# A change to a kernel

A Trainium2 kernel in Tile for eight cores. Each change is traced through the code before it is run; then its result is given, and at the end why.

## The inputs

From the reference program:

~~~python
D_MODEL = 1024
BATCH = 1
SEQ = 1024
DEPTH = 1
CHUNK = 64
LEFT_CHUNKS = 8
BAND = LEFT_CHUNKS + 1
N_MEM = 256
D_MIX = D_MODEL
ATT_HEADS = 8
ATT_HEAD_DIM = 64
D_ATT = ATT_HEADS * ATT_HEAD_DIM
CONV_GROUPS = 8
CONV_GROUP_DIM = 64
D_CONV = CONV_GROUPS * CONV_GROUP_DIM
CONV_W = 3
MAX_REL = 256
N_REL = 2 * MAX_REL + 1
D_IN_PROJ = 3 * D_ATT + 3 * D_CONV
X_HEADS = 4
X_HEAD_DIM = 128
D_X = X_HEADS * X_HEAD_DIM
N_EXPERTS = 32
TOP_K = 4
D_FF = D_MODEL
SWIGLU_LIMIT = 7.0
SWIGLU_ALPHA = 1.702
EXPERT_BLOCK = 128
EPS = 1e-6
NEG_INF = -1e30
kernel_name = "hybrid_chunk_attn_shortconv_memxattn_moe"
_drawn_inputs = setup_float32
def setup_float32(seed: int = 0) -> dict:
    key = jax.random.key(0)
    ks = jax.random.split(key, 26)
    f32 = jnp.float32
    def nrm(k, shape, scale):
        return jax.random.normal(k, shape, f32) * scale
    def gain(k, shape):
        return 1.0 + 0.1 * jax.random.normal(k, shape, f32)
    L = DEPTH
    return {
        "x": nrm(ks[0], (BATCH, SEQ, D_MODEL), 1.0),
        "mem": nrm(ks[1], (BATCH, N_MEM, D_MODEL), 1.0),
        "norm_mix_g": gain(ks[2], (L, D_MODEL)),
        "w_in": nrm(ks[3], (L, D_MODEL, D_IN_PROJ), D_MODEL ** -0.5),
        "q_norm_g": gain(ks[4], (L, ATT_HEAD_DIM)),
        "k_norm_g": gain(ks[5], (L, ATT_HEAD_DIM)),
        "rel_bias": nrm(ks[6], (L, ATT_HEADS, N_REL), 0.5),
        "conv_w": nrm(ks[7], (L, CONV_W, D_CONV), 0.5),
        "out_norm_a_g": gain(ks[8], (L, D_ATT)),
        "out_norm_b_g": gain(ks[9], (L, D_CONV)),
        "w_out": nrm(ks[10], (L, D_MIX, D_MODEL), D_MIX ** -0.5),
        "norm_xattn_g": gain(ks[11], (L, D_MODEL)),
        "norm_mem_g": gain(ks[12], (L, D_MODEL)),
        "w_xq": nrm(ks[13], (L, D_MODEL, D_X), D_MODEL ** -0.5),
        "w_xkv": nrm(ks[14], (L, D_MODEL, 2 * D_X), D_MODEL ** -0.5),
        "xq_norm_g": gain(ks[15], (L, X_HEAD_DIM)),
        "xk_norm_g": gain(ks[16], (L, X_HEAD_DIM)),
        "w_xo": nrm(ks[17], (L, D_X, D_MODEL), D_X ** -0.5),
        "norm_ffn_g": gain(ks[18], (L, D_MODEL)),
        "w_router": nrm(ks[19], (L, D_MODEL, N_EXPERTS), D_MODEL ** -0.5),
        "b_router": nrm(ks[20], (L, N_EXPERTS), 0.01),
        "w_gate_up": nrm(ks[21], (L, N_EXPERTS, D_MODEL, 2 * D_FF), D_MODEL ** -0.5),
        "b_gate_up": nrm(ks[22], (L, N_EXPERTS, 2 * D_FF), 0.02),
        "w_down": nrm(ks[23], (L, N_EXPERTS, D_FF, D_MODEL), D_FF ** -0.5),
        "b_down": nrm(ks[24], (L, N_EXPERTS, D_MODEL), 0.02),
    }
def setup_float32(seed=0):
    import zlib
    import numpy as np
    out = dict(_drawn_inputs(seed))
    spreads = {}
    factors = {'b_gate_up': 6.836, 'b_down': 7.877}
    for name, (base, spread) in spreads.items():
        noise = np.random.default_rng([zlib.crc32(name.encode()), seed]).standard_normal(out[name].shape)
        drawn = base * np.exp(spread * noise) if base else spread * noise
        out[name] = __import__('jax').numpy.asarray(drawn.astype(out[name].dtype))
    for name, factor in factors.items():
        out[name] = (out[name] * factor).astype(out[name].dtype)
    return out
def setup_inputs():
    return {k: jnp.asarray(v).astype(jnp.bfloat16) for k, v in setup_float32(0).items()}
~~~

## The kernel

This version passes the check below.

~~~python
import concourse.bass as bass
from concourse import mybir
BF = mybir.dt.bfloat16
F32 = mybir.dt.float32
H = mybir.dt.float16
I32 = mybir.dt.int32
U32 = mybir.dt.uint32
ALL = ("core_a", "core_b", "hbm")
A = mybir.AluOpType
AF = mybir.ActivationFunctionType
AX = mybir.AxisListType
GROUPS = [list(range(8))]
EPS = 1e-6
C = 256
NE = 4
def input_shard_spec():
    return {
        "x": (None, ALL, None),
        "rel_bias": (None, ALL, None),
        "conv_w": (None, None, ALL),
        "w_xkv": (None, None, ALL),
        "w_gate_up": (None, ALL, None, None),
        "b_gate_up": (None, ALL, None),
        "w_down": (None, ALL, None, None),
        "b_down": (None, ALL, None),
    }
def kernel(tc, ins, outs):
    nc = tc.nc
    V, S, PE, G = nc.vector, nc.scalar, nc.tensor, nc.gpsimd
    out = outs[0]
    mem = ins["mem"][0]
    from contextlib import ExitStack
    stack = ExitStack()
    top = stack.enter_context(tc.sbuf_pool(name="top", bufs=1))
    wpool = stack.enter_context(tc.sbuf_pool(name="wpool", bufs=1))
    dr = stack.enter_context(tc.tile_pool(name="dr", bufs=1, space=bass.MemoryType.DRAM))
    p1 = ExitStack()
    a = p1.enter_context(tc.sbuf_pool(name="a", bufs=1))
    b2 = p1.enter_context(tc.sbuf_pool(name="b2", bufs=2))
    ps = p1.enter_context(tc.psum_pool(name="ps", bufs=2))
    R2 = 10
    S.add_instruction(mybir.InstLoadActFuncSet(act_func_set_id=6, name=nc.get_next_instruction_name(), engine=mybir.EngineType.Activation))
    x_own = a.tile([128, 1024], BF, name="x_own")
    nc.sync.dma_start(out=x_own[:], in_=ins["x"][0])
    ms_t = []
    for i in range(2):
        t = b2.tile([128, 1024], BF, name=f"mem{i}", tag="r2", bufs=R2)
        nc.scalar.dma_start(out=t[:], in_=mem[i * 128:(i + 1) * 128, :])
        ms_t.append(t)
    pid = nc.sync.partition_id()
    w_in_b = a.tile([128, 8, 384], BF, name="w_in_b", tag="w8")
    wi = ins["w_in"][0]
    for slot, g in enumerate((0, 1, 2, 4, 3, 5)):
        nc.sync.dma_start(out=w_in_b[:, :, slot * 64:(slot + 1) * 64],
                          in_=wi[:, bass.ds(pid * 64 + g * 512, 64)].rearrange("(p k) c -> p k c", p=128))
    w_xkv_b = b2.tile([128, 8, 128], BF, name="w_xkv_b", tag="r2", bufs=R2)
    nc.scalar.dma_start(out=w_xkv_b[:], in_=ins["w_xkv"][0].rearrange("(p k) c -> p k c", p=128))
    gm_b = a.tile([128, 2, 8], BF, name="gm_b")
    for i, nm in enumerate(("norm_mix_g", "norm_mem_g")):
        nc.scalar.dma_start(out=gm_b[:, i, :], in_=ins[nm][0].rearrange("(p k) -> p k", p=128))
    ones_f = top.tile([128, 128], F32, name="ones_f")
    V.memset(ones_f[:], 1.0)
    ident = top.tile([128, 128], BF, name="ident")
    ident_h = top.tile([128, 128], H, name="ident_h")
    G.affine_select(out=ident_h[:], in_=ones_f[:], pattern=[[-1, 128]], compare_op=A.is_equal, fill=0.0, base=0, channel_multiplier=1)
    G.tensor_copy(ident[:], ident_h[:])
    epst = top.tile([128, 1], F32, name="epst")
    V.memset(epst[:], EPS)
    def rstd(pool, src, scale, name, shape, eps=None, dt=F32, bufs=2):
        t = pool.tile(shape, F32, name=name + "_ln", tag="rs_ln" + str(shape), bufs=1)
        r = pool.tile(shape, dt, name=name + "_rs", tag="rs_rs" + str(shape) + str(dt), bufs=bufs)
        S.activation(t[:], src, AF.Ln, bias=(epst if eps is None else eps)[0:shape[0], :], scale=scale)
        S.activation(r[:], t[:], AF.Exp, scale=-0.5)
        return r
    def transpose_to(dst, src_t, evac, tag="tp"):
        tp = ps.tile([128, 8, 128], H, name="tp", tag="tp")
        for k in range(8):
            PE.transpose(tp[:, k, :], src_t[:, k::8], ident_h[:])
        evac(dst, tp)
    junk = a.tile([128, 1024], H, name="junk")
    hT2 = [a.tile([128, 8, 4, 128], H, name=f"hT{i}", tag=f"hTh{i}") for i in range(2)]
    hTo = b2.tile([128, 8, 128], H, name="hTo", tag="r2", bufs=R2)
    ss = a.tile([128, 2], F32, name="ss")
    S.activation(junk[:, 0:512], x_own[:, 0:512], AF.Square, accum_out=ss[:, 0:1])
    V.scalar_tensor_tensor(junk[:, 512:1024], x_own[:, 512:1024], 1.0, x_own[:, 512:1024], A.mult, A.mult, accum_out=ss[:, 1:2])
    ssum = a.tile([128, 1], F32, name="ssum")
    V.tensor_tensor(ssum[:], ss[:, 0:1], ss[:, 1:2], A.add)
    rx = rstd(b2, ssum[:], 1.0 / 1024, "rx", [128, 1])
    xn = b2.tile([128, 1024], H, name="xn", tag="r2", bufs=R2)
    V.tensor_scalar(xn[:], x_own[:], rx[:], None, A.mult)
    for i in range(2):
        tp = ps.tile([128, 8, 128], H, name="tp", tag="tp")
        for k in range(4):
            PE.transpose(tp[:, k, :], xn[:, 4 * i + k::8], ident_h[:])
        (V.tensor_copy if i == 0 else S.copy)(hTo[:, 4 * i:4 * i + 4, :], tp[:, 0:4, :])
    with tc.collective(replica_groups=GROUPS, shared_outs=[hT2[0][:], hT2[1][:]], sems=2) as cc:
        for i in range(2):
            inc = cc.remote_dma_broadcast_einops(hT2[i][:], hTo[:, 4 * i:4 * i + 4, :], remote_sem=cc.sems[i], repeat="R p k f -> S p R k f")
            cc.wait_inc(cc.sems[i], inc, acquire=[hT2[i][:]])
    anti = top.tile([128, 128], BF, name="anti")
    G.affine_select(out=anti[:], in_=ones_f[:], pattern=[[1, 128]], compare_op=A.is_equal, fill=0.0, base=-127, channel_multiplier=1)
    ustrict = top.tile([128, 128], BF, name="ustrict")
    G.affine_select(out=ustrict[:], in_=ones_f[:], pattern=[[1, 128]], compare_op=A.is_gt, fill=0.0, base=0, channel_multiplier=-1)
    ones_bf = top.tile([128, 128], BF, name="ones_bf")
    V.memset(ones_bf[:], 1.0)
    ones128 = top.tile([128, 128], BF, name="ones128")
    V.memset(ones128[:], 1.0 / 128)
    blk64 = top.tile([128, 128], BF, name="blk64")
    V.memset(blk64[:], 0.0)
    V.memset(blk64[0:64, 0:64], 1.0 / 64)
    V.memset(blk64[64:128, 64:128], 1.0 / 64)
    blk512 = top.tile([128, 128], BF, name="blk512")
    V.memset(blk512[:], 0.0)
    V.memset(blk512[0:64, 0:64], 1.0 / 512)
    V.memset(blk512[64:128, 64:128], 1.0 / 512)
    epsy = top.tile([128, 1], F32, name="epsy")
    V.memset(epsy[0:64, :], EPS)
    V.memset(epsy[64:128, :], EPS / 4096)
    iota_c = top.tile([128, C], F32, name="iota_c")
    G.iota(iota_c[:], [[1, C]], base=0, channel_multiplier=0, allow_small_or_imprecise_dtypes=True)
    iota_b = top.tile([128, C], BF, name="iota_b")
    G.tensor_copy(iota_b[:], iota_c[:])
    trash = top.tile([128, 2], F32, name="trash")
    G.iota(trash[:], [[128, 2]], base=1024, channel_multiplier=1, allow_small_or_imprecise_dtypes=True)
    info = top.tile([128, 8, NE, 5], BF, name="info")
    G.iota(info[:, :, :, 0], [[0, 8], [0, NE]], base=0, channel_multiplier=1, allow_small_or_imprecise_dtypes=True)
    G.iota(info[:, :, :, 1], [[128, 8], [0, NE]], base=0, channel_multiplier=0, allow_small_or_imprecise_dtypes=True)
    V.memset(info[:, :, :, 2], 1.0)
    scan01 = top.tile([128, NE, 8], F32, name="scan01")
    V.memset(scan01[:], 1.0)
    V.memset(scan01[:, :, 0:1], 0.0)
    def scale_rows(eng, dst, w, g, n):
        for k in range(n):
            eng.tensor_scalar(dst[:, k, :], w[:, k, :], g[:, k:k + 1], None, A.mult)
    ext = nc.dram_tensor("ext_bias", [768], BF)
    nc.sync.dma_start(out=ext[:][0:384].rearrange("(o n) -> o n", o=1), in_=ins["rel_bias"][0][:, 129:513])
    with nc.allow_non_contiguous_dma(reason="tiny"):
        nc.sync.dma_start(out=ext[:][384:768].rearrange("(o n u) -> o n u", o=1, u=1), in_=bass.AP(ins["rel_bias"], 512, [[1, 1], [0, 384], [1, 1]]))
    bias = a.tile([128, 5, 128], BF, name="bias")
    for j in range(5):
        nc.sync.dma_start(out=bias[:, j, :], in_=bass.AP(ext, 512 - 128 * j, [[1, 128], [1, 128]]))
    par_b = a.tile([128, 24], BF, name="par_b")
    V.memset(par_b[:], 0.0)
    with nc.allow_non_contiguous_dma(reason="tiny"):
        nc.sync.dma_start(out=par_b[0:64, 16:17], in_=ins["q_norm_g"][0].rearrange("(p o) -> p o", o=1))
        nc.sync.dma_start(out=par_b[64:128, 16:17], in_=ins["k_norm_g"][0].rearrange("(p o) -> p o", o=1))
        nc.sync.dma_start(out=par_b[64:128, 19:22], in_=ins["conv_w"][0].rearrange("w c -> c w"))
        nc.sync.dma_start(out=par_b[:, 17:18], in_=ins["xq_norm_g"][0].rearrange("(p o) -> p o", o=1))
        nc.sync.dma_start(out=par_b[:, 18:19], in_=ins["xk_norm_g"][0].rearrange("(p o) -> p o", o=1))
        nc.sync.dma_start(out=par_b[0:64, 8:16], in_=ins["out_norm_a_g"][0].rearrange("(r p) -> p r", p=64))
        nc.sync.dma_start(out=par_b[64:128, 8:16], in_=ins["out_norm_b_g"][0].rearrange("(r p) -> p r", p=64))
    par = a.tile([128, 24], F32, name="par")
    g_x, g_o, gqk, gxf, cw = par[:, 0:8], par[:, 8:16], par[:, 16:17], par[:, 17:19], par[:, 19:22]
    bguf = top.tile([128, NE, 16], F32, name="bguf")
    def after(dst, src):
        G.tensor_copy(dst, src)
    w_xq_b = a.tile([128, 8, 512], BF, name="w_xq_b", tag="w8")
    wo = ins["w_out"][0].rearrange("(h r p) n -> h p r n", h=2, p=64)
    w_xo = a.tile([128, 4, 1024], BF, name="w_xo", tag="w8b")
    x3 = top.tile([128, 1024], F32, name="x3")
    h3 = top.tile([128, 1024], H, name="h3")
    bdn = top.tile([128, NE, 8], BF, name="bdn")
    NQ = 4
    CW = 1024 // NQ
    zbufs = [dr.tile([1280, CW], BF, name=f"zbuf{i}") for i in range(NQ)]
    hbuf = dr.tile([1024, 1024], H, name="hbuf")
    zero = a.tile([128, 512], BF, name="zero")
    G.memset(zero[:], 0.0)
    wgu_t, wdn_t = [None] * NE, [None] * NE
    def after_act(dst, src):
        S.copy(dst, src)
    def load_gu(e, pool, tag, gate=None, after=after):
        wg = pool.tile([128, 8, 2048], BF, name=f"wgu{e}", tag=tag)
        if gate is not None:
            for k in range(8):
                after(wg[0:1, k, 0:1], gate)
        src = ins["w_gate_up"][0, e].rearrange("(p k) n -> p k n", p=128)
        for k in range(8):
            nc.sync.dma_start(out=wg[:, k, :], in_=src[:, k, :])
        wgu_t[e] = wg
        return wg
    def load_dn(e, pool, tag, gate=None, after=after):
        wd = pool.tile([128, 8, 1024], BF, name=f"wdn{e}", tag=tag)
        if gate is not None:
            for k in range(0, 8, 2):
                after(wd[0:1, k, 0:1], gate)
        src = ins["w_down"][0, e].rearrange("(p k) n -> p k n", p=128)
        for k in range(0, 8, 2):
            nc.sync.dma_start(out=wd[:, k:k + 2, :], in_=src[:, k:k + 2, :])
        wdn_t[e] = wd
        return wd
    gz = a.tile([128, 1], F32, name="gz")
    V.tensor_scalar(gz[:], hTo[:, 7, 0:1], 0.0, None, A.mult)
    gm = a.tile([128, 2, 8], F32, name="gm")
    V.tensor_scalar(gm[:].rearrange("p i k -> p (i k)"), gm_b[:].rearrange("p i k -> p (i k)"), gz[:], None, A.add)
    g_mix, g_mem = gm[:, 0, :], gm[:, 1, :]
    w_in = a.tile([128, 8, 384], H, name="w_in")
    w_xkv = a.tile([128, 8, 128], H, name="w_xkv")
    scale_rows(V, w_xkv, w_xkv_b, g_mem, 8)
    scale_rows(V, w_in, w_in_b, g_mix, 8)
    mss = a.tile([128, 2], F32, name="mss")
    for i in range(2):
        S.activation(junk[:], ms_t[i][:], AF.Square, bias=gz[:], accum_out=mss[:, i:i + 1])
    mrs = rstd(b2, mss[:], 1.0 / 1024, "rm", [128, 2])
    hmT = [b2.tile([128, 8, 128], H, name=f"hmT{i}", tag="r2", bufs=R2) for i in range(2)]
    kvp = ps.tile([128, 2, 128], F32, name="kvp", tag="mm")
    for i in range(2):
        hm = b2.tile([128, 1024], H, name="hm", tag="r2", bufs=R2)
        V.tensor_scalar(hm[:], ms_t[i][:], mrs[:, i:i + 1], None, A.mult)
        transpose_to(hmT[i][:], hm, lambda d, t: V.tensor_copy(d, t[:]))
        for k in range(8):
            PE.matmul(kvp[:, i, :], lhsT=w_xkv[:, k, :], rhs=hmT[i][:, k, :], start=k == 0, stop=k == 7)
    kvm = a.tile([128, 256], H, name="kvm")
    V.tensor_copy(kvm[:], kvp[:].rearrange("p i m -> p (i m)"))
    kva = a.tile([128, 8, 256], H, name="kva")
    with tc.collective(replica_groups=GROUPS, shared_outs=[kva[:]], sems=1) as cc:
        inc = cc.remote_dma_broadcast_einops(kva[:], kvm[:], remote_sem=cc.sems[0], repeat="R p f -> S p R f")
        cc.wait_inc(cc.sems[0], inc, acquire=[kva[:]])
    gate1 = hT2[1][0:1, 0, 0, 0:1]
    G.dma_start(out=bguf[:], in_=ins["b_gate_up"][0].rearrange("e (p c) -> p e c", p=128))
    after_act(w_xq_b[0:1, 0, 0:1], gate1)
    after_act(w_xo[0:1, 0, 0:1], gate1)
    nc.sync.dma_start(out=w_xq_b[:], in_=ins["w_xq"][0].rearrange("(p k) c -> p k c", p=128))
    nc.sync.dma_start(out=w_xo[:], in_=ins["w_xo"][0].rearrange("(h p) n -> p h n", p=128))
    g_ffn = a.tile([128, 1024], BF, name="g_ffn")
    after_act(g_ffn[0:1, 0:1], gate1)
    g_xb = a.tile([128, 1024], BF, name="g_xb")
    after_act(g_xb[0:1, 0:1], gate1)
    nc.sync.dma_start(out=g_xb[:], in_=bass.AP(ins["norm_xattn_g"], 0, [[0, 128], [1, 1024]]))
    nc.sync.dma_start(out=g_ffn[:], in_=bass.AP(ins["norm_ffn_g"], 0, [[0, 128], [1, 1024]]))
    w_r = a.tile([128, 8, 32], BF, name="w_r")
    nc.sync.dma_start(out=w_r[:], in_=ins["w_router"][0].rearrange("(p k) c -> p k c", p=128))
    b_r = a.tile([128, 32], BF, name="b_r")
    nc.sync.dma_start(out=b_r[:], in_=bass.AP(ins["b_router"], 0, [[0, 128], [1, 32]]))
    gk = a.tile([128, 1], F32, name="gk")
    V.tensor_scalar(gk[:], hT2[1][:, 0, 0, 0:1], 0.0, None, A.mult)
    V.tensor_scalar(par[:], par_b[:], gk[:], None, A.add)
    qn = b2.tile([128, 1024], H, name="qn", tag="r2", bufs=R2)
    kn = b2.tile([128, 1024], H, name="kn", tag="r2", bufs=R2)
    G.memset(qn[64:128, :], 0.0)
    G.memset(kn[64:128, :], 0.0)
    vcg = b2.tile([128, 1024], H, name="vcg", tag="r2", bufs=R2)
    bgs = b2.tile([128, 1024], H, name="bgs", tag="r2", bufs=R2)
    u = a.tile([128, 1026], H, name="u")
    G.memset(u[0:64, :], 0.0)
    G.memset(u[64:128, 0:2], 0.0)
    cdiag = a.tile([128, 3, 128], H, name="cdiag")
    for w in range(3):
        G.tensor_scalar(cdiag[:, w, :], ident_h[:], cw[:, w:w + 1], None, A.mult)
    vtok = b2.tile([128, 8, 128], H, name="vtok", tag="r2", bufs=R2)
    G.memset(vtok[:, :, 64:128], 1.0)
    yT = a.tile([128, 1024], H, name="yT")
    AB = [ps.tile([128, 2, 512], F32, name="AB", tag="big") for _ in range(2)]
    Cc = [ps.tile([128, 512], F32, name="Cc", tag="mm") for _ in range(2)]
    def proj(kh, hf):
        for m, dst in ((0, AB[hf][:, 0, :]), (2, Cc[hf][:]), (1, AB[hf][:, 1, :])):
            for k in range(4):
                PE.matmul(dst, lhsT=w_in[:, 4 * kh + k, m * 128:(m + 1) * 128], rhs=hT2[kh][:, 4 * hf:4 * hf + 4, k, :], start=kh == 0 and k == 0, stop=kh == 1 and k == 3, skip_group_check=True)
    proj(0, 0)
    proj(0, 1)
    V.tensor_scalar(gqk[0:64, :], gqk[0:64, :], 0.125, None, A.mult)
    for hf in range(2):
        cs = slice(hf * 512, hf * 512 + 512)
        proj(1, hf)
        sq = b2.tile([128, 512], BF, name="sq", tag="sq")
        S.activation(sq[:], AB[hf][:, 0, :], AF.Square)
        V.tensor_copy(bgs[64:128, cs], Cc[hf][0:64, :])
        V.tensor_copy(vcg[:, cs], AB[hf][:, 1, :])
        V.scalar_tensor_tensor(u[64:128, 2 + hf * 512:514 + hf * 512], Cc[hf][64:128, :], 1.0 / 64, vcg[64:128, cs], A.mult, A.mult)
        msq = ps.tile([128, 512], F32, name="msq", tag="tp" if hf == 0 else "mm")
        PE.matmul(msq[:], lhsT=blk64[:], rhs=sq[:], start=True, stop=True)
        r = rstd(b2, msq[:], 1.0, "rqk", [128, 512], bufs=1)
        V.scalar_tensor_tensor(qn[0:64, cs], AB[hf][0:64, 0, :], gqk[0:64, :], r[0:64, :], A.mult, A.mult)
        V.scalar_tensor_tensor(kn[0:64, cs], AB[hf][64:128, 0, :], gqk[64:128, :], r[64:128, :], A.mult, A.mult)
        tp = ps.tile([128, 8, 128], H, name="tpv", tag="tp")
        for i in range(4):
            tb = 4 * hf + i
            PE.transpose(tp[:, i, :], vcg[:, tb * 128:(tb + 1) * 128], ident_h[:])
        V.tensor_copy(vtok[:, 4 * hf:4 * hf + 4, 0:64], tp[:, 0:4, 0:64])
    V.memset(bias[0:64, 4, 0:64], -1e30)
    V.memset(bias[64:128, 0, 64:128], -1e30)
    w_out = []
    for n in range(2):
        t = a.tile([128, 8, 512], BF, name=f"w_out{n}", tag=f"hTh{n}")
        after(t[0:1, 0, 0:1], w_xq_b[0:1, 0, 0:1])
        after(t[64:65, 0, 0:1], w_xq_b[64:65, 0, 0:1])
        for q in range(2):
            nc.sync.dma_start(out=t[64 * q:64 * q + 64, :, :], in_=wo[q][:, :, n * 512:(n + 1) * 512])
        w_out.append(t)
    load_gu(0, wpool, "wguA", w_out[1][0:1, 0, 0:1])
    hi = slice(64, 128)
    for b in range(8):
        nk = min(b, 4) + 1
        j0 = 5 - nk
        sp = ps.tile([128, 8, 128], F32, name="sp", tag="big")
        q_b = qn[:, b * 128:(b + 1) * 128]
        for j in range(j0, 5):
            first = j == j0 or j == 4
            PE.matmul(sp[:, j, :], lhsT=bias[:, j, :], rhs=anti[:], start=first, stop=False, skip_group_check=True)
        if nk > 1:
            kb = (b - nk + 1) * 128
            PE.matmul(sp[:, j0:4, :], lhsT=q_b, rhs=kn[:, kb:b * 128], start=False, stop=True, skip_group_check=True)
        PE.matmul(sp[:, 4, :], lhsT=q_b, rhs=kn[:, b * 128:(b + 1) * 128], start=False, stop=True, skip_group_check=True)
        negm = b2.tile([128, 1], F32, name="negm", tag="negm", bufs=3)
        V.tensor_reduce(negm[:], sp[:, j0:5, :].rearrange("p j k -> p (j k)"), AX.X, A.max, negate=True)
        pt = b2.tile([128, 5, 128], H, name="pt", tag="pt", bufs=3)
        S.activation(pt[:, j0:5, :].rearrange("p j k -> p (j k)"), sp[:, j0:5, :].rearrange("p j k -> p (j k)"), AF.Exp, bias=negm[:])
        tp = ps.tile([128, 8, 128], H, name="tpp", tag="tp")
        for j in range(j0, 5):
            PE.transpose(tp[:, j, :], pt[:, j, :], ident_h[:])
        pT = b2.tile([128, 5, 128], H, name="pT", tag="pT")
        V.tensor_copy(pT[:, j0:5, :], tp[:, j0:5, :])
        yp = ps.tile([128, 128], F32, name="yp", tag="mm")
        for j in range(j0, 5):
            PE.matmul(yp[:], lhsT=vtok[:, b - 4 + j, :], rhs=pT[:, j, :], start=j == j0, stop=j == 4)
        ld = b2.tile([64, 128], F32, name="ld", tag="ld")
        S.activation(ld[:], yp[64:128, :], AF.Ln)
        S.activation(ld[:], ld[:], AF.Exp, scale=-1.0)
        V.tensor_tensor(yT[0:64, b * 128:(b + 1) * 128], yp[0:64, :], ld[:], A.mult)
        if b == 0:
            for hf in range(2):
                cvp = ps.tile([128, 512], F32, name="cvp", tag="mm")
                for w in range(3):
                    PE.matmul(cvp[:], lhsT=cdiag[:, w, :], rhs=u[:, hf * 512 + w:hf * 512 + w + 512], start=w == 0, stop=w == 2)
                V.tensor_tensor(yT[hi, hf * 512:hf * 512 + 512], cvp[hi, :], bgs[hi, hf * 512:hf * 512 + 512], A.mult)
    Y = a.tile([128, 8, 128], H, name="Y")
    with tc.collective(replica_groups=GROUPS, shared_outs=[Y[:]], sems=1) as cc:
        inc = cc.remote_dma_broadcast_einops(Y[:], yT[:].rearrange("p (s t) -> p s t", s=8), remote_sem=cc.sems[0], rearrange="R p S t -> S p R t")
        cc.wait_inc(cc.sems[0], inc, acquire=[Y[:]])
    gx = a.tile([128, 1], F32, name="gx")
    V.tensor_scalar(gx[:], gxf[:, 0:1], gxf[:, 1:2], 128.0 ** -0.5, A.mult, A.mult)
    ksq = b2.tile([128, 4, 256], BF, name="ksq", tag="r2", bufs=R2)
    S.activation(ksq[:], kva[:, 0:4, :], AF.Square)
    knx = a.tile([128, 4, 256], H, name="knx")
    for i in range(2):
        kms = ps.tile([128, 512], F32, name="kms", tag="mm")
        PE.matmul(kms[:], lhsT=ones128[:], rhs=ksq[:, 2 * i:2 * i + 2, :], start=True, stop=True)
        r = rstd(b2, kms[:], 1.0, "rk", [128, 512], bufs=1)
        V.scalar_tensor_tensor(knx[:, 2 * i:2 * i + 2, :].rearrange("p h m -> p (h m)"), kva[:, 2 * i:2 * i + 2, :].rearrange("p h m -> p (h m)"), gx[:], r[:], A.mult, A.mult)
    vx = a.tile([128, 8, 128], H, name="vx")
    tp = ps.tile([128, 8, 128], H, name="tpx", tag="tp")
    for hh in range(4):
        for i in range(2):
            PE.transpose(tp[:, hh * 2 + i, :], kva[:, 4 + hh, i * 128:(i + 1) * 128], ident_h[:])
    V.tensor_copy(vx[:], tp[:])
    ysq = b2.tile([128, 8, 128], BF, name="ysq", tag="r2", bufs=R2)
    V.tensor_tensor(ysq[:, 0:4, :], Y[:, 0:4, :], Y[:, 0:4, :], A.mult)
    S.activation(ysq[:, 4:8, :], Y[:, 4:8, :], AF.Square)
    gateY = Y[0:1, 0, 0:1]
    load_gu(1, wpool, "wguB", gateY)
    load_dn(0, wpool, "wdnA", gateY)
    G.tensor_scalar(zero[0:1, 0:1], gateY, 0.0, None, A.mult)
    after(bdn[0:1, 0, 0:1], gateY)
    with nc.allow_non_contiguous_dma(reason="tiny"):
        nc.sync.dma_start(out=bdn[:], in_=ins["b_down"][0].rearrange("e (m p) -> p e m", p=128))
    for i in range(NQ):
        nc.sync.dma_start(out=zbufs[i][:].rearrange("(k p) n -> p k n", p=128), in_=zero[:, 0:CW].unsqueeze(1).to_broadcast([128, 10, CW]))
    yms = ps.tile([128, 128], F32, name="yms", tag="mm")
    for rr in range(8):
        PE.matmul(yms[:], lhsT=blk512[:], rhs=ysq[:, rr, :], start=rr == 0, stop=rr == 7)
    ry = rstd(b2, yms[:], 1.0, "ry", [128, 128], epsy, dt=F32)
    Yn = b2.tile([128, 8, 128], H, name="Yn", tag="r2", bufs=R2)
    mix = ps.tile([128, 2, 512], F32, name="mix", tag="big")
    for rr in range(8):
        V.scalar_tensor_tensor(Yn[:, rr, :], Y[:, rr, :], g_o[:, rr:rr + 1], ry[:], A.mult, A.mult)
    for n in range(2):
        for rr in range(8):
            PE.matmul(mix[:, n, :], lhsT=Yn[:, rr, :], rhs=w_out[n][:, rr, :], start=rr == 0, stop=rr == 7)
    x2 = b2.tile([128, 1024], F32, name="x2", tag="r4", bufs=1)
    xg32 = b2.tile([128, 1024], F32, name="xg32", tag="xg32", bufs=1)
    def norm_rows(res, nm, prev, gain, dst):
        s1 = b2.tile([128, 2], F32, name=nm + "s2", tag="nrs2")
        for n in range(2):
            h = slice(n * 512, (n + 1) * 512)
            V.tensor_tensor(prev[0][:, h], res[:, n, :], prev[1][:, h], A.add)
            S.activation(junk[:, h], prev[0][:, h], AF.Square, accum_out=s1[:, n:n + 1])
        st = b2.tile([128, 1], F32, name=nm + "s", tag="nrs")
        V.tensor_tensor(xg32[:, 0:512], prev[0][:, 0:512], gain[:, 0:512], A.mult)
        V.tensor_tensor(st[:], s1[:, 0:1], s1[:, 1:2], A.add)
        r = rstd(b2, st[:], 1.0 / 1024, nm, [128, 1])
        V.tensor_tensor(xg32[:, 512:1024], prev[0][:, 512:1024], gain[:, 512:1024], A.mult)
        V.tensor_scalar(dst[:, 0:512], xg32[:, 0:512], r[:], None, A.mult)
        S.activation(dst[:, 512:1024], xg32[:, 512:1024], AF.Copy, scale=r[:])
    h2 = b2.tile([128, 1024], H, name="h2", tag="r2", bufs=R2)
    norm_rows(mix, "r2", (x2, x_own), g_xb, h2)
    h2T = b2.tile([128, 8, 128], H, name="h2T", tag="r2", bufs=R2)
    def split_copy(d, t):
        V.tensor_copy(d[:, 0:4, :], t[:, 0:4, :])
        S.copy(d[:, 4:8, :], t[:, 4:8, :])
    transpose_to(h2T, h2, split_copy)
    xqp = ps.tile([128, 512], F32, name="xqp", tag="mm")
    for k in range(8):
        PE.matmul(xqp[:], lhsT=h2T[:, k, :], rhs=w_xq_b[:, k, :], start=k == 0, stop=k == 7)
    qsq = a.tile([128, 4], F32, name="qsq")
    qx = a.tile([128, 4, 128], H, name="qx")
    xq4 = xqp[:].rearrange("p (h d) -> p h d", h=4)
    V.tensor_copy(qx[:, 0:2, :], xq4[:, 0:2, :])
    S.copy(qx[:, 2:4, :], xq4[:, 2:4, :])
    for hh in range(4):
        S.activation(junk[:, hh * 128:(hh + 1) * 128], xqp[:, hh * 128:(hh + 1) * 128], AF.Square, accum_out=qsq[:, hh:hh + 1])
    rq = rstd(b2, qsq[:], 1.0 / 128, "rq", [128, 4])
    tp = ps.tile([128, 8, 128], H, name="tpq", tag="tp")
    for hh in range(4):
        PE.transpose(tp[:, hh, :], qx[:, hh, :], ident_h[:])
    qxT = a.tile([128, 4, 128], H, name="qxT")
    V.tensor_copy(qxT[:], tp[:, 0:4, :])
    sx = ps.tile([128, 4, 256], F32, name="sx", tag="big")
    px = b2.tile([128, 4, 256], H, name="px", tag="r2", bufs=R2)
    mx = a.tile([128, 4], F32, name="mx")
    dx = a.tile([128, 4], F32, name="dx")
    rdx = a.tile([128, 4], F32, name="rdx")
    tp = ps.tile([128, 8, 128], H, name="tpm", tag="tp")
    pxT = b2.tile([128, 8, 128], H, name="pxT", tag="r2", bufs=R2)
    ox = ps.tile([128, 4, 128], F32, name="ox", tag="mm")
    oxT = a.tile([128, 4, 128], H, name="oxT")
    for hh in range(4):
        PE.matmul(sx[:, hh, :], lhsT=qxT[:, hh, :], rhs=knx[:, hh, :], start=True, stop=True)
    for hh in range(4):
        V.tensor_reduce(mx[:, hh:hh + 1], sx[:, hh, :], AX.X, A.max, negate=True)
        V.tensor_tensor(mx[:, hh:hh + 1], mx[:, hh:hh + 1], rq[:, hh:hh + 1], A.mult)
        S.activation(px[:, hh, :], sx[:, hh, :], AF.Exp, bias=mx[:, hh:hh + 1], scale=rq[:, hh:hh + 1], accum_out=dx[:, hh:hh + 1])
    for hh in range(4):
        V.reciprocal(rdx[:, hh:hh + 1], dx[:, hh:hh + 1])
        V.tensor_scalar(px[:, hh, :], px[:, hh, :], rdx[:, hh:hh + 1], None, A.mult)
        for i in range(2):
            PE.transpose(tp[:, hh * 2 + i, :], px[:, hh, i * 128:(i + 1) * 128], ident_h[:])
        (V.tensor_copy if hh % 2 == 0 else S.copy)(pxT[:, 2 * hh:2 * hh + 2, :], tp[:, 2 * hh:2 * hh + 2, :])
        for i in range(2):
            PE.matmul(ox[:, hh, :], lhsT=vx[:, hh * 2 + i, :], rhs=pxT[:, hh * 2 + i, :], start=i == 0, stop=i == 1)
        (V.tensor_copy if hh % 2 == 1 else S.copy)(oxT[:, hh, :], ox[:, hh, :])
    xo = ps.tile([128, 2, 512], F32, name="xo", tag="big")
    for n in range(2):
        for hh in range(4):
            PE.matmul(xo[:, n, :], lhsT=oxT[:, hh, :], rhs=w_xo[:, hh, n * 512:(n + 1) * 512], start=hh == 0, stop=hh == 3)
    norm_rows(xo, "r3", (x3, x2), g_ffn, h3)
    gates = a.tile([128, 8, NE], F32, name="gates")
    gall = top.tile([128, 8, NE], F32, name="gall")
    with tc.collective(replica_groups=GROUPS, shared_outs=[hbuf[:], gall[:]], sems=2) as cc:
        inc = cc.remote_dma_broadcast_einops(hbuf[:], h3[:], remote_sem=cc.sems[0], repeat="R p f -> S (R p) f")
        cc.wait_inc(cc.sems[0], inc, acquire=[hbuf[:]])
        h3T = b2.tile([128, 8, 128], H, name="h3T", tag="r2", bufs=R2)
        transpose_to(h3T, h3, split_copy)
        lgp = ps.tile([128, 32], F32, name="lgp", tag="mm")
        for k in range(8):
            PE.matmul(lgp[:], lhsT=h3T[:, k, :], rhs=w_r[:, k, :], start=k == 0, stop=k == 7)
        lg = a.tile([128, 32], F32, name="lg")
        V.tensor_tensor(lg[:], lgp[:], b_r[:], A.add)
        t8 = a.tile([128, 8], F32, name="t8")
        V.max(t8[:], lg[:])
        nm8 = a.tile([128, 1], F32, name="nm8")
        V.tensor_scalar(nm8[:], t8[:, 0:1], -1.0, None, A.mult)
        ex = a.tile([128, 32], F32, name="ex")
        S.activation(ex[:], lg[:], AF.Exp, bias=nm8[:])
        gmr = a.tile([128, 32], F32, name="gmr")
        gs = a.tile([128, 1], F32, name="gs")
        V.scalar_tensor_tensor(gmr[:], lg[:], t8[:, 3:4], ex[:], A.is_ge, A.mult, accum_out=gs[:])
        V.reciprocal(gs[:], gs[:])
        V.tensor_scalar(gates[:].rearrange("p s e -> p (s e)"), gmr[:], gs[:], None, A.mult)
        inc = cc.remote_dma_broadcast_einops(gall[:], gates[:], remote_sem=cc.sems[1], rearrange="R p S e -> S p R e")
        cc.wait_inc(cc.sems[1], inc, acquire=[gall[:]])
    p1.close()
    wpool3 = stack.enter_context(tc.sbuf_pool(name="wpool3", bufs=1))
    m1 = stack.enter_context(tc.sbuf_pool(name="m1", bufs=1))
    m2 = stack.enter_context(tc.sbuf_pool(name="m2", bufs=2))
    gT, sT, lT = [], [], []
    yTe = []
    for i in range(2):
        for lst, nm in ((gT, "gt"), (sT, "st"), (lT, "lt")):
            t = m1.tile([128, C], BF, name=f"{nm}{i}")
            G.memset(t[:], 0.0)
            lst.append(t)
        t = m1.tile([128, 8, C], BF, name=f"yTe{i}")
        G.memset(t[:], 0.0)
        yTe.append(t)
    NB = C // 128
    pr = ExitStack()
    ohp = pr.enter_context(tc.sbuf_pool(name="ohp", bufs=2))
    psr = pr.enter_context(tc.psum_pool(name="psr", bufs=1))
    msk = m1.tile([128, 8, NE], BF, name="msk")
    V.tensor_scalar(msk[:], gall[:], 0.0, None, A.is_gt)
    mflat = msk[:].rearrange("p r e -> p (r e)")
    totp = psr.tile([128, 8, NE], F32, name="totp")
    PE.matmul(totp[:].rearrange("p r e -> p (r e)"), lhsT=ones_bf[:], rhs=mflat, start=True, stop=True)
    intra = psr.tile([128, 8, NE], F32, name="intra")
    PE.matmul(intra[:].rearrange("p r e -> p (r e)"), lhsT=ustrict[:], rhs=mflat, start=True, stop=True)
    tot = m1.tile([128, NE, 8], F32, name="tot")
    V.tensor_copy(tot[:], totp[:].rearrange("p r e -> p e r"))
    incl = m1.tile([128, NE, 8], F32, name="incl")
    V.tensor_tensor_scan(incl[:].rearrange("p e r -> p (e r)"), scan01[:].rearrange("p e r -> p (e r)"), tot[:].rearrange("p e r -> p (e r)"), 0.0, A.mult, A.add)
    base = m1.tile([128, NE, 8], F32, name="base")
    V.tensor_tensor(base[:], incl[:], tot[:], A.subtract)
    pos = m1.tile([128, NE, 8], F32, name="pos")
    V.scalar_tensor_tensor(pos[:], intra[:].rearrange("p r e -> p e r"), 1.0, base[:], A.add, A.add)
    V.tensor_tensor(pos[:], pos[:], msk[:].rearrange("p r e -> p e r"), A.mult)
    V.tensor_scalar(pos[:], pos[:], -1.0, None, A.add)
    V.tensor_copy(info[:, :, :, 3], gall[:])
    ghi = m1.tile([128, 8, NE], F32, name="ghi")
    V.tensor_copy(ghi[:], info[:, :, :, 3])
    V.tensor_tensor(info[:, :, :, 4], gall[:], ghi[:], A.subtract)
    def slot_tables(e, pool, pp, tag):
        oh = ohp.tile([128, 8, C], BF, name="oh", tag="oh")
        idp = pp.tile([128, NB, 5], F32, name="idp", tag=tag)
        for rr in range(8):
            V.tensor_scalar(oh[:, rr, :], iota_b[:], pos[:, e, rr:rr + 1], None, A.is_equal)
        for bk in range(NB):
            for rr in range(8):
                PE.matmul(idp[:, bk, :], lhsT=oh[:, rr, bk * 128:(bk + 1) * 128], rhs=info[:, rr, e, :], start=rr == 0, stop=rr == 7)
        idf5 = pool.tile([128, NB, 5], F32, name="idf5", tag="idf5")
        V.tensor_copy(idf5[:], idp[:])
        tok = pool.tile([128, NB], F32, name="tok", tag="tok")
        V.tensor_tensor(tok[:], idf5[:, :, 0], idf5[:, :, 1], A.add)
        idg = pool.tile([128, NB], U32, name="idg", tag=f"idg{e}")
        V.tensor_copy(idg[:], tok[:])
        inv = pool.tile([128, NB], F32, name="inv", tag="inv")
        V.tensor_scalar(inv[:], idf5[:, :, 2], -1.0, -1.0, A.mult, A.subtract)
        V.tensor_tensor(inv[:], inv[:], trash[:], A.mult)
        V.tensor_tensor(inv[:], inv[:], tok[:], A.add)
        ids = pool.tile([128, NB], U32, name="ids", tag=f"ids{e}")
        V.tensor_copy(ids[:], inv[:])
        gsl = pool.tile([128, NB], F32, name="gsl", tag=f"gsl{e}")
        V.tensor_tensor(gsl[:], idf5[:, :, 3], idf5[:, :, 4], A.add)
        return idg, ids, gsl
    def gather(idg, bk, pool):
        xg = pool.tile([128, 1024], H, name="xg", tag="xg", bufs=4)
        G.indirect_dma_start(out=xg[:], out_offset=None, in_=hbuf[:], in_offset=bass.IndirectOffsetOnAxis(ap=idg[:, bk:bk + 1], axis=0))
        return xg
    tabs, xgs = [None] * NE, [None] * NE
    cnt = m1.tile([1, NE], I32, name="cnt")
    for e in range(NE):
        tabs[e] = slot_tables(e, m1, psr, f"idp{e % 2}")
        if e < 2:
            xgs[e] = [gather(tabs[e][0], bk, m2) for bk in range(NB)]
        if e == 0:
            V.tensor_scalar(cnt[:], incl[0:1, :, 7], 3.0, float(C), A.add, A.min)
            V.tensor_scalar(cnt[:], cnt[:], -4, None, A.bitwise_and)
            V.tensor_scalar(cnt[:], cnt[:], 4, None, A.max)
    pr.close()
    m3 = stack.enter_context(tc.sbuf_pool(name="m3", bufs=2))
    for e in range(2, NE):
        xgs[e] = [gather(tabs[e][0], bk, m3) for bk in range(NB)]
    gate3 = xgs[1][NB - 1][0:1, 0:1]
    load_dn(1, wpool3, "wdnB", gate3, after_act)
    load_gu(2, wpool3, "wguC", gate3, after_act)
    load_dn(2, wpool3, "wdnC", gate3, after_act)
    regs = []
    for eng in (PE, S, V):
        rl = []
        for e in range(NE):
            n = eng.value_load(cnt[0:1, e:e + 1], min_val=4, max_val=C)
            sr = eng.shape_register(e)
            eng.move_shape([sr], [[(1, n)]])
            rl.append(sr)
        regs.append(rl)
    rP, rS, rV = regs
    psm = stack.enter_context(tc.psum_pool(name="psm", bufs=2))
    bdnf = m1.tile([128, NE, 8], F32, name="bdnf")
    V.tensor_copy(bdnf[:], bdn[:])
    def load_x(e):
        xgT = m2.tile([128, 8, C], BF, name="xgT", tag="xgT")
        for bk in range(NB):
            xg = xgs[e][bk]
            tp = psm.tile([128, 8, 128], H, name="tpe", tag="tp")
            for k in range(8):
                PE.transpose(tp[:, k, :], xg[:, k::8], ident_h[:])
            V.tensor_copy(xgT[:, :, bk * 128:(bk + 1) * 128], tp[:])
        return xgT
    def gate_up(e, j, xgT, actT):
        gl = psm.tile([128, 2, C], F32, name="gl", tag="gl", bufs=3)
        for half in range(2):
            for k in range(8):
                PE.matmul(gl[:, half, :].shape_from_register(rP[e]), lhsT=wgu_t[e][:, k, 2 * j + half::16], rhs=xgT[:, k, :].shape_from_register(rP[e]), start=k == 0, stop=k == 7)
        gt, st, lt = gT[j % 2], sT[j % 2], lT[j % 2]
        V.tensor_scalar(gt[:].shape_from_register(rV[e]), gl[:, 0, :].shape_from_register(rV[e]), bguf[:, e, 2 * j:2 * j + 1], 7.0, A.add, A.min)
        S.activation(st[:].shape_from_register(rS[e]), gt[:].shape_from_register(rS[e]), AF.Silu, scale=1.702)
        V.tensor_scalar(lt[:].shape_from_register(rV[e]), gl[:, 1, :].shape_from_register(rV[e]), bguf[:, e, 2 * j + 1:2 * j + 2], 7.0, A.add, A.min)
        V.tensor_scalar(lt[:], lt[:], -7.0, 1.0, A.max, A.add)
        V.tensor_tensor(actT[:, j, :], st[:], lt[:], A.mult)
    def down(e, m, actT):
        yp = psm.tile([128, C], F32, name="ype", tag="ype")
        for j in range(8):
            PE.matmul(yp[:].shape_from_register(rP[e]), lhsT=wdn_t[e][:, j, m * 128:(m + 1) * 128], rhs=actT[:, j, :].shape_from_register(rP[e]), start=j == 0, stop=j == 7)
        V.tensor_scalar(yTe[e % 2][:, m, :].shape_from_register(rV[e]), yp[:].shape_from_register(rV[e]), 1.0 / 1.702, bdnf[:, e, m:m + 1], A.mult, A.add)
    NM = 8 // NQ
    def put(e, qs):
        idg, ids, gsl = tabs[e]
        for bk in range(NB):
            tp = psm.tile([128, 8, 128], BF, name="tpy", tag="tp")
            yr = m2.tile([128, 1024], BF, name="yr", tag="yr", bufs=3)
            m0, m1_ = qs[0] * NM, (qs[-1] + 1) * NM
            for m in range(m0, m1_):
                PE.transpose(tp[:, m, :], yTe[e % 2][:, m, bk * 128:(bk + 1) * 128], ident[:])
            S.activation(yr[:, m0 * 128:m1_ * 128], tp[:, m0:m1_, :].rearrange("p m d -> p (m d)"), AF.Copy, scale=gsl[:, bk:bk + 1])
            for q in qs:
                G.indirect_dma_start(out=zbufs[q][:], out_offset=bass.IndirectOffsetOnAxis(ap=ids[:, bk:bk + 1], axis=0), in_=yr[:, q * CW:(q + 1) * CW], in_offset=None, compute_op=A.add, bounds_check=1279, oob_is_err=True)
    xT = load_x(0)
    for e in range(NE):
        actT = m2.tile([128, 8, C], BF, name="actT", tag="actT")
        for j in range(8):
            gate_up(e, j, xT, actT)
            if j == 0 and e > 0:
                put(e - 1, range(NQ))
        if e == 0:
            load_gu(3, wpool, "wguA")
        if e + 1 < NE:
            xT = load_x(e + 1)
            for m in range(8):
                down(e, m, actT)
            if e == 0:
                load_dn(3, wpool, "wdnA")
    zr = wpool.tile([128, 2, NQ, 8, CW], BF, name="zr", tag="wguB")
    zin, rall = [zr[:, 0, q] for q in range(NQ)], [zr[:, 1, q] for q in range(NQ)]
    e = NE - 1
    res = m1.tile([128, 1024], BF, name="res")
    with tc.collective(replica_groups=GROUPS, shared_outs=[*zin, *rall], sems=2 * NQ) as cc:
        for q in range(NQ):
            cols = slice(q * CW, (q + 1) * CW)
            for m in range(q * 8 // NQ, (q + 1) * 8 // NQ):
                down(e, m, actT)
            put(e, [q])
            inc = cc.remote_dma_broadcast_einops(zin[q], zbufs[q][0:1024, :], remote_sem=cc.sems[q], rearrange="R (S p) f -> S p R f", sizes={"S": 8})
            cc.wait_inc(cc.sems[q], inc, acquire=[zin[q]])
        for q in range(NQ):
            cols = slice(q * CW, (q + 1) * CW)
            fp = psm.tile([128, CW], F32, name="fp", tag="fin", bufs=1)
            for rr in range(8):
                PE.matmul(fp[:], lhsT=ident[:], rhs=zin[q][:, rr, :], start=rr == 0, stop=rr == 7)
            V.tensor_tensor(res[:, cols], fp[:], x3[:, cols], A.add)
            inc = cc.remote_dma_broadcast_einops(rall[q], res[:, cols], remote_sem=cc.sems[NQ + q], repeat="R p f -> S p R f")
            cc.wait_inc(cc.sems[NQ + q], inc, acquire=[rall[q]])
            nc.sync.dma_start(out=out[0][:, cols].rearrange("(r p) f -> p r f", p=128), in_=rall[q])
    stack.close()
~~~

## The check

Each version is built for the chip and then run in the instruction-level simulator with its race detector on. The run must end, and the outputs must be finite and agree with the reference within bounds. A version can fail by a data race, a semaphore race, a deadlock, NaN or inf, wrong values, a read of memory that it has not written, or a refusal by the build. The simulator fills memory that was never written with NaN and refuses most reads of bytes that still belong to an earlier tile. Tile gives a tile its slot at its first write; tiles of one tag take their slots in the order in which the code first writes them, while other ready work may be reordered; a deadlock over slots is found when the kernel is built.

## Change 1, to the kernel above

~~~diff
--- before.py
+++ after.py
@@ -11,7 +11,7 @@
 AX = mybir.AxisListType
 GROUPS = [list(range(8))]
 EPS = 1e-6
-C = 256
+C = 128
 NE = 4
 def input_shard_spec():
     return {
@@ -475,7 +475,8 @@
     NB = C // 128
     pr = ExitStack()
     ohp = pr.enter_context(tc.sbuf_pool(name="ohp", bufs=2))
-    psr = pr.enter_context(tc.psum_pool(name="psr", bufs=1))
+    psr_s = ExitStack()
+    psr = psr_s.enter_context(tc.psum_pool(name="psr", bufs=1))
     msk = m1.tile([128, 8, NE], BF, name="msk")
     V.tensor_scalar(msk[:], gall[:], 0.0, None, A.is_gt)
     mflat = msk[:].rearrange("p r e -> p (r e)")
@@ -497,7 +498,7 @@
     ghi = m1.tile([128, 8, NE], F32, name="ghi")
     V.tensor_copy(ghi[:], info[:, :, :, 3])
     V.tensor_tensor(info[:, :, :, 4], gall[:], ghi[:], A.subtract)
-    def slot_tables(e, pool, pp, tag):
+    def slot_tables(e, pool, pp, tag, sfx=""):
         oh = ohp.tile([128, 8, C], BF, name="oh", tag="oh")
         idp = pp.tile([128, NB, 5], F32, name="idp", tag=tag)
         for rr in range(8):
@@ -509,21 +510,65 @@
         V.tensor_copy(idf5[:], idp[:])
         tok = pool.tile([128, NB], F32, name="tok", tag="tok")
         V.tensor_tensor(tok[:], idf5[:, :, 0], idf5[:, :, 1], A.add)
-        idg = pool.tile([128, NB], U32, name="idg", tag=f"idg{e}")
+        idg = pool.tile([128, NB], U32, name="idg", tag=f"idg{e}{sfx}")
         V.tensor_copy(idg[:], tok[:])
         inv = pool.tile([128, NB], F32, name="inv", tag="inv")
         V.tensor_scalar(inv[:], idf5[:, :, 2], -1.0, -1.0, A.mult, A.subtract)
-        V.tensor_tensor(inv[:], inv[:], trash[:], A.mult)
+        V.tensor_tensor(inv[:], inv[:], trash[:, 0:NB], A.mult)
         V.tensor_tensor(inv[:], inv[:], tok[:], A.add)
-        ids = pool.tile([128, NB], U32, name="ids", tag=f"ids{e}")
+        ids = pool.tile([128, NB], U32, name="ids", tag=f"ids{e}{sfx}")
         V.tensor_copy(ids[:], inv[:])
-        gsl = pool.tile([128, NB], F32, name="gsl", tag=f"gsl{e}")
+        gsl = pool.tile([128, NB], F32, name="gsl", tag=f"gsl{e}{sfx}")
         V.tensor_tensor(gsl[:], idf5[:, :, 3], idf5[:, :, 4], A.add)
         return idg, ids, gsl
-    def gather(idg, bk, pool):
-        xg = pool.tile([128, 1024], H, name="xg", tag="xg", bufs=4)
+    def gather(idg, bk, pool, bufs=4, tag="xg"):
+        xg = pool.tile([128, 1024], H, name="xg", tag=tag, bufs=bufs)
         G.indirect_dma_start(out=xg[:], out_offset=None, in_=hbuf[:], in_offset=bass.IndirectOffsetOnAxis(ap=idg[:, bk:bk + 1], axis=0))
         return xg
+    def load_x(xg_l, psm):
+        xgT = m2.tile([128, 8, C], BF, name="xgT", tag="xgT")
+        for bk in range(NB):
+            xg = xg_l[bk]
+            tp = psm.tile([128, 8, 128], H, name="tpe", tag="tp")
+            for k in range(8):
+                PE.transpose(tp[:, k, :], xg[:, k::8], ident_h[:])
+            V.tensor_copy(xgT[:, :, bk * 128:(bk + 1) * 128], tp[:])
+        return xgT
+    def gate_up(e, j, wg, xgT, actT, psm, dyn=True):
+        gl = psm.tile([128, 2, C], F32, name="gl", tag="gl", bufs=3)
+        p = (lambda ap: ap.shape_from_register(rP[e])) if dyn else (lambda ap: ap)
+        v = (lambda ap: ap.shape_from_register(rV[e])) if dyn else (lambda ap: ap)
+        sc = (lambda ap: ap.shape_from_register(rS[e])) if dyn else (lambda ap: ap)
+        for half in range(2):
+            for k in range(8):
+                PE.matmul(p(gl[:, half, :]), lhsT=wg[:, k, 2 * j + half::16], rhs=p(xgT[:, k, :]), start=k == 0, stop=k == 7)
+        gt, st, lt = gT[j % 2], sT[j % 2], lT[j % 2]
+        V.tensor_scalar(v(gt[:]), v(gl[:, 0, :]), bguf[:, e, 2 * j:2 * j + 1], 7.0, A.add, A.min)
+        S.activation(sc(st[:]), sc(gt[:]), AF.Silu, scale=1.702)
+        V.tensor_scalar(v(lt[:]), v(gl[:, 1, :]), bguf[:, e, 2 * j + 1:2 * j + 2], 7.0, A.add, A.min)
+        V.tensor_scalar(lt[:], lt[:], -7.0, 1.0, A.max, A.add)
+        V.tensor_tensor(actT[:, j, :], st[:], lt[:], A.mult)
+    def down(e, m, wd, actT, yt, psm, dyn=True):
+        yp = psm.tile([128, C], F32, name="ype", tag="ype")
+        p = (lambda ap: ap.shape_from_register(rP[e])) if dyn else (lambda ap: ap)
+        v = (lambda ap: ap.shape_from_register(rV[e])) if dyn else (lambda ap: ap)
+        for j in range(8):
+            PE.matmul(p(yp[:]), lhsT=wd[:, j, m * 128:(m + 1) * 128], rhs=p(actT[:, j, :]), start=j == 0, stop=j == 7)
+        V.tensor_scalar(v(yt[:, m, :]), v(yp[:]), 1.0 / 1.702, bdnf[:, e, m:m + 1], A.mult, A.add)
+    NM = 8 // NQ
+    def put(tab, yt, qs, psm):
+        idg, ids, gsl = tab
+        for bk in range(NB):
+            tp = psm.tile([128, 8, 128], BF, name="tpy", tag="tp")
+            yr = m2.tile([128, 1024], BF, name="yr", tag="yr", bufs=3)
+            m0, m1_ = qs[0] * NM, (qs[-1] + 1) * NM
+            for m in range(m0, m1_):
+                PE.transpose(tp[:, m, :], yt[:, m, bk * 128:(bk + 1) * 128], ident[:])
+            S.activation(yr[:, m0 * 128:m1_ * 128], tp[:, m0:m1_, :].rearrange("p m d -> p (m d)"), AF.Copy, scale=gsl[:, bk:bk + 1])
+            for q in qs:
+                G.indirect_dma_start(out=zbufs[q][:], out_offset=bass.IndirectOffsetOnAxis(ap=ids[:, bk:bk + 1], axis=0), in_=yr[:, q * CW:(q + 1) * CW], in_offset=None, compute_op=A.add, bounds_check=1279, oob_is_err=True)
+    bdnf = m1.tile([128, NE, 8], F32, name="bdnf")
+    V.tensor_copy(bdnf[:], bdn[:])
     tabs, xgs = [None] * NE, [None] * NE
     cnt = m1.tile([1, NE], I32, name="cnt")
     for e in range(NE):
@@ -534,6 +579,33 @@
             V.tensor_scalar(cnt[:], incl[0:1, :, 7], 3.0, float(C), A.add, A.min)
             V.tensor_scalar(cnt[:], cnt[:], -4, None, A.bitwise_and)
             V.tensor_scalar(cnt[:], cnt[:], 4, None, A.max)
+    psr_s.close()
+    pcnt = m1.tile([1, 1], I32, name="pcnt")
+    pmax = m1.tile([1, 1], F32, name="pmax")
+    V.tensor_reduce(pmax[:], incl[0:1, :, 7], AX.X, A.max)
+    V.tensor_scalar(pcnt[:], pmax[:], float(C - 1), None, A.add)
+    V.tensor_scalar(pcnt[:], pcnt[:], C.bit_length() - 1, None, A.arith_shift_right)
+    V.tensor_scalar(pcnt[:], pcnt[:], -1, 0, A.add, A.max)
+    npass = nc.values_load(pcnt[0:1, 0:1], min_val=0, max_val=1024 // C - 1)
+    kept = list(wgu_t), list(wdn_t)
+    with tc.If(npass > 0):
+        pov = ExitStack()
+        pso = pov.enter_context(tc.psum_pool(name="pso", bufs=1))
+        with tc.For_i(0, npass):
+            V.tensor_scalar(pos[:], pos[:], float(-C), None, A.add)
+            for e in range(NE):
+                wg = load_gu(e, wpool3, "wguC")
+                wd = load_dn(e, wpool3, "wdnC")
+                tab = slot_tables(e, m1, pso, "idpo", "o")
+                xT = load_x([gather(tab[0], bk, m2, 3, "yr") for bk in range(NB)], pso)
+                actT = m2.tile([128, 8, C], BF, name="actT", tag="actT")
+                for j in range(8):
+                    gate_up(e, j, wg, xT, actT, pso, False)
+                for m in range(8):
+                    down(e, m, wd, actT, yTe[e % 2], pso, False)
+                put(tab, yTe[e % 2], range(NQ), pso)
+        pov.close()
+    wgu_t[:], wdn_t[:] = kept
     pr.close()
     m3 = stack.enter_context(tc.sbuf_pool(name="m3", bufs=2))
     for e in range(2, NE):
@@ -553,58 +625,19 @@
         regs.append(rl)
     rP, rS, rV = regs
     psm = stack.enter_context(tc.psum_pool(name="psm", bufs=2))
-    bdnf = m1.tile([128, NE, 8], F32, name="bdnf")
-    V.tensor_copy(bdnf[:], bdn[:])
-    def load_x(e):
-        xgT = m2.tile([128, 8, C], BF, name="xgT", tag="xgT")
-        for bk in range(NB):
-            xg = xgs[e][bk]
-            tp = psm.tile([128, 8, 128], H, name="tpe", tag="tp")
-            for k in range(8):
-                PE.transpose(tp[:, k, :], xg[:, k::8], ident_h[:])
-            V.tensor_copy(xgT[:, :, bk * 128:(bk + 1) * 128], tp[:])
-        return xgT
-    def gate_up(e, j, xgT, actT):
-        gl = psm.tile([128, 2, C], F32, name="gl", tag="gl", bufs=3)
-        for half in range(2):
-            for k in range(8):
-                PE.matmul(gl[:, half, :].shape_from_register(rP[e]), lhsT=wgu_t[e][:, k, 2 * j + half::16], rhs=xgT[:, k, :].shape_from_register(rP[e]), start=k == 0, stop=k == 7)
-        gt, st, lt = gT[j % 2], sT[j % 2], lT[j % 2]
-        V.tensor_scalar(gt[:].shape_from_register(rV[e]), gl[:, 0, :].shape_from_register(rV[e]), bguf[:, e, 2 * j:2 * j + 1], 7.0, A.add, A.min)
-        S.activation(st[:].shape_from_register(rS[e]), gt[:].shape_from_register(rS[e]), AF.Silu, scale=1.702)
-        V.tensor_scalar(lt[:].shape_from_register(rV[e]), gl[:, 1, :].shape_from_register(rV[e]), bguf[:, e, 2 * j + 1:2 * j + 2], 7.0, A.add, A.min)
-        V.tensor_scalar(lt[:], lt[:], -7.0, 1.0, A.max, A.add)
-        V.tensor_tensor(actT[:, j, :], st[:], lt[:], A.mult)
-    def down(e, m, actT):
-        yp = psm.tile([128, C], F32, name="ype", tag="ype")
-        for j in range(8):
-            PE.matmul(yp[:].shape_from_register(rP[e]), lhsT=wdn_t[e][:, j, m * 128:(m + 1) * 128], rhs=actT[:, j, :].shape_from_register(rP[e]), start=j == 0, stop=j == 7)
-        V.tensor_scalar(yTe[e % 2][:, m, :].shape_from_register(rV[e]), yp[:].shape_from_register(rV[e]), 1.0 / 1.702, bdnf[:, e, m:m + 1], A.mult, A.add)
-    NM = 8 // NQ
-    def put(e, qs):
-        idg, ids, gsl = tabs[e]
-        for bk in range(NB):
-            tp = psm.tile([128, 8, 128], BF, name="tpy", tag="tp")
-            yr = m2.tile([128, 1024], BF, name="yr", tag="yr", bufs=3)
-            m0, m1_ = qs[0] * NM, (qs[-1] + 1) * NM
-            for m in range(m0, m1_):
-                PE.transpose(tp[:, m, :], yTe[e % 2][:, m, bk * 128:(bk + 1) * 128], ident[:])
-            S.activation(yr[:, m0 * 128:m1_ * 128], tp[:, m0:m1_, :].rearrange("p m d -> p (m d)"), AF.Copy, scale=gsl[:, bk:bk + 1])
-            for q in qs:
-                G.indirect_dma_start(out=zbufs[q][:], out_offset=bass.IndirectOffsetOnAxis(ap=ids[:, bk:bk + 1], axis=0), in_=yr[:, q * CW:(q + 1) * CW], in_offset=None, compute_op=A.add, bounds_check=1279, oob_is_err=True)
-    xT = load_x(0)
+    xT = load_x(xgs[0], psm)
     for e in range(NE):
         actT = m2.tile([128, 8, C], BF, name="actT", tag="actT")
         for j in range(8):
-            gate_up(e, j, xT, actT)
+            gate_up(e, j, wgu_t[e], xT, actT, psm)
             if j == 0 and e > 0:
-                put(e - 1, range(NQ))
+                put(tabs[e - 1], yTe[(e - 1) % 2], range(NQ), psm)
         if e == 0:
             load_gu(3, wpool, "wguA")
         if e + 1 < NE:
-            xT = load_x(e + 1)
+            xT = load_x(xgs[e + 1], psm)
             for m in range(8):
-                down(e, m, actT)
+                down(e, m, wdn_t[e], actT, yTe[e % 2], psm)
             if e == 0:
                 load_dn(3, wpool, "wdnA")
     zr = wpool.tile([128, 2, NQ, 8, CW], BF, name="zr", tag="wguB")
@@ -615,8 +648,8 @@
         for q in range(NQ):
             cols = slice(q * CW, (q + 1) * CW)
             for m in range(q * 8 // NQ, (q + 1) * 8 // NQ):
-                down(e, m, actT)
-            put(e, [q])
+                down(e, m, wdn_t[e], actT, yTe[e % 2], psm)
+            put(tabs[e], yTe[e % 2], [q], psm)
             inc = cc.remote_dma_broadcast_einops(zin[q], zbufs[q][0:1024, :], remote_sem=cc.sems[q], rearrange="R (S p) f -> S p R f", sizes={"S": 8})
             cc.wait_inc(cc.sems[q], inc, acquire=[zin[q]])
         for q in range(NQ):
~~~

### Trace

1. The diff, hunk by hunk.
 - `C` goes from 256 to 128, so `NB` = 1. This resizes `iota_c`, `iota_b`, `oh`, `gT/sT/lT`, `yTe`, `xgT`, `actT`, `gl`, `ype`.
 - `psr` gets its own `ExitStack`, closed earlier.
 - `slot_tables` gains `sfx` for the tags `idg`, `ids`, `gsl`, and `trash` is sliced `[:, 0:NB]`.
 - `gather` gains `bufs` and `tag`.
 - `load_x`, `gate_up`, `down`, `put` and `bdnf` move up and take tiles and `psm` as arguments, with a `dyn` switch.
 - New: `pcnt`, `pmax`, `npass`, then `tc.If` around `tc.For_i` with pool `pso`, weight tags `wguC`/`wdnC`, and in-place `pos -= C`.
 - The callers are reworded.

2. Pass count. `incl` is a scan whose multiplier `scan01` is 0 at rank 0, so `incl[0:1, :, 7]` is each expert's total. `pmax` takes the maximum. `pcnt` = max+127, shifted right by `C.bit_length() - 1` = 8-1 = 7, then minus 1, floored at 0. Max 0: 127>>7=0, -1, 0. Max 128: 255>>7=1, giving 0. Max 129: 256>>7=2, giving 1. Max 256: 383>>7=2, giving 1. Max 1024: 1151>>7=8, giving 7, the declared `max_val`. All values lie far below 2^24, so the float arithmetic is exact. The shift acts on an int32 tile, and the Trainium skill says logical shifts are exact on raw bits; on these values, none negative, the arithmetic shift gives the same. The count is right.

3. Does every routed token land exactly once? Main tables are built from the original `pos` before the loop, matching 0..127. Trip 0 subtracts 128, so position 128 becomes 0 and 255 becomes 127; positions 0..127 turn negative and match nothing. Unrouted tokens sit at -1, then -129. Trip 1 would serve 256..383. `tabs` are finished tiles, and the overflow tables use tags ending in `o`, so `ids0`, `idg0` and `gsl0` survive. Shared tags `idf5`, `tok`, `inv` are consumed inside each call. The partition of tokens is complete and disjoint.

4. Empty slots. In an unused slot `idp` is zero, so `tok` = 0 and row 0 of `hbuf` is gathered, a written row. `inv` = 1 - 0 = 1, times `trash[:, 0:1]` = 1024+p, gives rows 1024..1151, inside the 1280 and unique within one DMA. `gsl` is 0, so the addition is 0. Filled slots give `inv` 0 and the token's row. The scatter stays in bounds.

5. Static variant inside the loop. `rP`, `rV`, `rS` are assigned after the `If`; could the early calls touch an unbound name? With `dyn=False` the chosen lambda is the plain one, and the other lambda is never evaluated. Full 128 columns of `gl`, `gt`, `st`, `lt`, `actT` and `yp` are written before each read. Later the main pass writes only n columns of `gt`, `st`, `yTe`; the rest hold finite values from the overflow pass or an earlier expert, or the memset zeros, and those of `yTe` meet `gsl` = 0. The full-width `lt[:], -7.0, 1.0` repeats on stale columns, max then add 1. It could grow by 1 per repeat, staying finite and small.

6. PSUM space. `psr` held `totp`, `intra`, `idp0`, `idp1`: 4 banks, closed by `psr_s.close()`. `pso`, bufs=1: `idpo` 1, `tp` 1, `gl` with bufs=3 gives 3, `ype` 1, thus 6 of 8. `gl` is 2×128×4 = 1 KiB, one padded bank. `psm` later takes 2+3+2+1 = 8. Both halves of `gl` share a bank: half 0 ends with `stop` before half 1's start clears the bits, and the Trainium skill says only bits are cleared, not data. No later matmul adds to half 0. The banks fit.

7. Slots in the loop. `wguC` has one buffer: `load_gu(0)` fills it, e=1 waits until the gate-up matmuls of e=0 finish, and those need nothing from e=1. `wdnC` likewise. Tag `yr` has 3 slots: each e first writes one `xg` (1024 fp16, 2048 B) and then one `yr` (1024 bf16, 2048 B), and both have readers that finish. `gl` cycles through three slots over 8 j. The order of first writes follows the order of use, so no wait cycle forms.

8. Weights remembered. `kept` copies the lists with `wgu_t[0]`, `wgu_t[1]`, `wdn_t[0]` before the loop overwrites indices 0..3. `wgu_t[:], wdn_t[:] = kept` restores them, so the main pass for e=0 reads `wguA`, still live. `load_gu(2, wpool3, "wguC", gate3, after_act)` then takes the slot once the last loop reader is done.

9. Accumulation order on `zbufs`. Two scatters hitting the same token through different experts would lose an addend if in flight together; the Trainium skill warns that accumulating DMAs need a wait on the earlier semaphore. Each `put` writes the pool tile `zbufs[q]`, whose write-after-write dependency is tracked, and the loop edge drains with barriers. The zero fill writes the same tile earlier. The reads at `zbufs[q][0:1024, :]` come after the last `put`.

10. Could cores that take different branches hang? No collective line sits inside the `If`. A core with `npass` 0 reaches `zin` early, but its send into a peer's `zr` needs the peer's readiness for the shared output, and `zr` takes the slot `wguB` only after `wgu1` is done, which follows the peer's loop. The `hbuf`/`gall` waits precede `pos`. The reset at the back edge concerns loop semaphores; the printed lines do not show the collective's semaphores among them.

11. Pool nesting. `pso` opens and closes inside the `If`; `ohp` stays open for `oh` inside the loop and closes with `pr.close()` before `m3` opens. `bdnf` is copied from `bdn` before the loop reads it. `xgs[0]`, `xgs[1]` lie under tag `xg`, untouched by the loop's `yr` gathers. SBUF growth is a few small m1 tiles, while the C-sized tiles halve.

12. Weighing. No step ends in a fault. The riskiest new access is the accumulating scatter of the overflow pass beside that of the main pass, ordered by the tracked writes to `zbufs[q][:]` in `put`. The remaining doubt is the builder's handling of a loop with a register bound inside an `If`. The forecast is that the check passes.

Verdict before the run: it passes the check (chance of passing: 72 in 100).

### Result

The version passed the check.

## Why change 1 passed

A near version deadlocked:

~~~text
concourse.bass_interp.DeadlockException: Deadlock detected!
Tile wgu1_1555 (needed by I-1556, InstDMACopy from kernel.py::179) is waiting for a slot of tag 'wguC' of pool 'wpool3' (bufs=1); all of that tag's slots are held by wgu0_1214.
Tile wdn1_1564 (needed by I-1565, InstDMACopy from kernel.py::189) is waiting for a slot of tag 'wdnC' of pool 'wpool3' (bufs=1); all of that tag's slots are held by wdn0_1223.
If the tiles on a line above must be live at the same time, raise bufs= for their tag or give some of them another tag.
Core 0, ins I-1618, InstMatmult from kernel.py::544 deadlocked waiting for instruction I-1556, InstDMACopy from kernel.py::179 to complete in instruction I-1618
[cut]
~~~

From that version to this one:

~~~diff
--- before.py
+++ after.py
@@ -588,4 +588,5 @@
     V.tensor_scalar(pcnt[:], pcnt[:], -1, 0, A.add, A.max)
     npass = nc.values_load(pcnt[0:1, 0:1], min_val=0, max_val=1024 // C - 1)
+    kept = list(wgu_t), list(wdn_t)
     with tc.If(npass > 0):
         pov = ExitStack()
@@ -605,4 +606,5 @@
                 put(tab, yTe[e % 2], range(NQ), pso)
         pov.close()
+    wgu_t[:], wdn_t[:] = kept
     pr.close()
     m3 = stack.enter_context(tc.sbuf_pool(name="m3", bufs=2))
~~~

The place where the near version broke is the weight lists. `load_gu` ends with `wgu_t[e] = wg` and `load_dn` with `wdn_t[e] = wd`, so tracing the overflow body for e = 0..3 replaces all four entries with tiles of the one-buffer tags "wguC" and "wdnC". The main pass picks its weights with `wgu_t[e]` and `wdn_t[e]`. `kept = list(wgu_t), list(wdn_t)` copies the lists before the `If`, and `wgu_t[:], wdn_t[:] = kept` puts back `wgu_t[0]`, `wgu_t[1]`, `wdn_t[0]`; the later loads then fill the other entries.

The near version differs only by those two lines. Without them the main pass's `wgu_t[0]` and `wdn_t[0]` name the loop's tiles. The message shows it: `wgu1_1555` waits for a slot held by `wgu0_1214`, and `wdn1_1564` for one held by `wdn0_1223`. A reader of the loop's `wgu0` stands after the loop, so its release comes too late, while the loop's e = 1 load needs the slot first. The rule comes from the message together with the code: a slot is freed only after every reader of its tile, by the object and not by its tag.

On a chip. No chip run of this version is shown, and a pass in the simulator leaves that open.

The trace in hindsight. Step 8 decided it: it names the copy and the restore and what they preserve, though not the deadlock they prevent. Step 10 is right that `zr` takes the slot `wguB` only after the peer's loop: the readers of `wgu1` are matmuls of the main pass that write tiles of `psm`, a pool of all 8 banks that waits for the users of the closed `pso`, and the `If` is scheduled as one unit. It is false at "The `hbuf`/`gall` waits precede `pos`" as far as `hbuf` goes: `cc.wait_inc` executes nothing by itself and holds later accesses of its acquired buffer, so the wait for `hbuf` falls on the gathers, which come after `pos` is computed. No hang follows from that. Step 6's 6 and 8 banks recount correctly, and so does step 2's 7. Step 12 named the accumulating scatters as the riskiest access and did not weigh the weight lists; the near run shows that dropping their restore is enough to deadlock. Step 10 leaned on unseen collective internals. The pass settles the doubt about the builder's handling of a register-bound loop in an `If`; whether any core ran a loop trip is not shown.

To carry over. When a new block reuses loader helpers that record tiles in a shared list, check which tile each later reader of that list then names, and whether that late reader keeps a one-buffer slot that the block itself must refill.
